# A change to a kernel

A Trainium2 kernel in Tile for eight cores. Each change is traced through the code before it is run; then its result is given, and at the end why.

## The inputs

From the reference program:

~~~python
D_MODEL = 1024
BATCH = 1
SEQ = 256
DEPTH = 2
CTX_LEN = 256
GRID_W = 64
ROPE_BASE = 10000.0
EPS = 1e-6
Q_BLOCK = 128
MLA_HEADS = 8
MLA_Q_RANK = 256
MLA_KV_RANK = 128
MLA_NOPE = 64
MLA_ROPE = 32
MLA_V = 64
MLA_QK = MLA_NOPE + MLA_ROPE
CONV_CH = 512
CONV_W = 31
GQA_HEADS = 8
GQA_KV_HEADS = 2
GQA_HD = 64
N_BRANCH = 3
IN_SIZES = (MLA_Q_RANK, MLA_KV_RANK, MLA_ROPE, 2 * CONV_CH, GQA_HEADS * GQA_HD, GQA_KV_HEADS * GQA_HD, GQA_KV_HEADS * GQA_HD, N_BRANCH * D_MODEL)
D_IN = MLA_Q_RANK + MLA_KV_RANK + MLA_ROPE + 2 * CONV_CH + GQA_HEADS * GQA_HD + 2 * GQA_KV_HEADS * GQA_HD + N_BRANCH * D_MODEL
N_EXPERTS = 16
N_GROUPS = 4
EXPERTS_PER_GROUP = N_EXPERTS // N_GROUPS
TOP_K = 2
D_EXPERT = 512
kernel_name = "hybrid_mla_conformer_gqa_moe_dit"
_drawn_inputs = setup_float32
def setup_float32(seed: int = 0) -> dict:
    key = jax.random.key(0)
    ks = jax.random.split(key, 32)
    cnt = [0]
    def nrm(shape, scale):
        k = ks[cnt[0]]
        cnt[0] += 1
        return scale * jax.random.normal(k, shape, jnp.float32)
    def gain(shape):
        return 1.0 + nrm(shape, 0.02)
    L, D, E, F = DEPTH, D_MODEL, N_EXPERTS, D_EXPERT
    return {
        'x': nrm((BATCH, SEQ, D), 1.0),
        'c': nrm((BATCH, D), 1.0),
        'ctx': nrm((BATCH, CTX_LEN, D), 1.0),
        'c_ctx': nrm((D,), 1.0),
        'w_mod': nrm((L, D, 6 * D), 0.5 * D ** -0.5),
        'b_mod': nrm((L, 6 * D), 0.02),
        'norm1_g': gain((L, D)),
        'norm2_g': gain((L, D)),
        'w_in': nrm((L, D, D_IN), D ** -0.5),
        'mla_q_norm': gain((L, MLA_Q_RANK)),
        'mla_kv_norm': gain((L, MLA_KV_RANK)),
        'mla_w_uq': nrm((L, MLA_Q_RANK, MLA_HEADS * MLA_QK), MLA_Q_RANK ** -0.5),
        'mla_w_ukv': nrm((L, MLA_KV_RANK, MLA_HEADS * (MLA_NOPE + MLA_V)), MLA_KV_RANK ** -0.5),
        'mla_q_gain': gain((L, MLA_QK)),
        'mla_k_gain': gain((L, MLA_QK)),
        'mla_w_o': nrm((L, MLA_HEADS * MLA_V, D), (MLA_HEADS * MLA_V) ** -0.5),
        'conv_w': nrm((L, CONV_W, CONV_CH), CONV_W ** -0.5),
        'conv_b': nrm((L, CONV_CH), 0.02),
        'conv_ln_g': gain((L, CONV_CH)),
        'conv_ln_b': nrm((L, CONV_CH), 0.02),
        'conv_w_o': nrm((L, CONV_CH, D), CONV_CH ** -0.5),
        'gqa_q_gain': gain((L, GQA_HD)),
        'gqa_k_gain': gain((L, GQA_HD)),
        'gqa_w_o': nrm((L, GQA_HEADS * GQA_HD, D), (GQA_HEADS * GQA_HD) ** -0.5),
        'w_out': nrm((L, D, D), D ** -0.5),
        'router_w': nrm((D, E), D ** -0.5),
        'router_bias': nrm((E,), 0.01),
        'moe_w_gate': nrm((L, E, D, F), D ** -0.5),
        'moe_w_up': nrm((L, E, D, F), D ** -0.5),
        'moe_w_down': nrm((L, E, F, D), F ** -0.5),
    }
def setup_float32(seed=0):
    import zlib
    import numpy as np
    out = dict(_drawn_inputs(seed))
    spreads = {}
    factors = {'norm1_g': 8.0,
     'mla_q_norm': 8.0,
     'mla_kv_norm': 4.573,
     'mla_q_gain': 8.0,
     'mla_k_gain': 8.0,
     'conv_b': 10.697,
     'conv_ln_g': 3.034,
     'conv_ln_b': 4.478,
     'gqa_q_gain': 8.0,
     'gqa_k_gain': 8.0}
    for name, (base, spread) in spreads.items():
        noise = np.random.default_rng([zlib.crc32(name.encode()), seed]).standard_normal(out[name].shape)
        drawn = base * np.exp(spread * noise) if base else spread * noise
        out[name] = __import__('jax').numpy.asarray(drawn.astype(out[name].dtype))
    for name, factor in factors.items():
        out[name] = (out[name] * factor).astype(out[name].dtype)
    return out
def setup_inputs():
    return {k: jnp.asarray(v).astype(jnp.bfloat16) for k, v in setup_float32(0).items()}
~~~

## The kernel

This version passes the check below. Parts that the changes do not touch are left out, as marked.

~~~python
import numpy as np
import concourse.bass as bass
from concourse import mybir
CORES = ("core_a", "core_b", "hbm")
BF = mybir.dt.bfloat16
HF = mybir.dt.float16
F32 = mybir.dt.float32
ACT = mybir.ActivationFunctionType
ALU = mybir.AluOpType
AX = mybir.AxisListType
EPS = 1e-6
GROUPS = [list(range(8))]
# ... lines 13 to 60 left out
def _consts():
    i = np.arange(128)
    ident = np.eye(128)
    onesd = np.full((128, 128), 1 / 1024)
# ... lines 65 to 87 left out
    lnsel = np.zeros((16, 128), np.float32)
# ... lines 89 to 92 left out
def kernel(tc, ins, outs):
# ... lines 94 to 102 left out
    d_ln = nc.inline_tensor(c_ln, name="const_ln")
    from contextlib import ExitStack
    es = ExitStack()
    with es:
        cst = es.enter_context(tc.sbuf_pool(name="cst", bufs=1))
        wts = es.enter_context(tc.sbuf_pool(name="wts", bufs=1))
        act = es.enter_context(tc.sbuf_pool(name="act", bufs=1))
        tmp = es.enter_context(tc.sbuf_pool(name="tmp", bufs=2))
        psm = es.enter_context(tc.psum_pool(name="psm", bufs=5))
        pss = es.enter_context(tc.psum_pool(name="pss", bufs=3))
        def mm_tile(shape, name, dt=F32):
            return psm.tile(shape, dt, name=name, tag="mm")
        def st_tile(shape, name, dt=F32):
# ... lines 116 to 123 stand in the diff
                                  reason="throttle")
            wq.append(i)
            return i
        def ag(out, in_, pattern, stream=None):
# ... lines 128 to 137 left out
        rows_c = cst.tile([16, 128], BF, name="rows_c")
        nc.sync.dma_start(out=rows_c[0:8], in_=ins["c"][0].rearrange("(k p) -> k p", p=128))
        nc.sync.dma_start(out=rows_c[8:16], in_=ins["c_ctx"][:].rearrange("(k p) -> k p", p=128))
        cmat = cst.tile([128, c_all.shape[1]], F32, name="cmat")
        nc.sync.dma_start(out=cmat[:, 0:128], in_=d_all[:, 0:128])
        rows_a = cst.tile([128, 128], BF, name="rows_a")
        nc.vector.memset(rows_a[:], 0.0)
        nc.gpsimd.dma_start(out=rows_a[16:28], in_=ins["b_mod"][:, :].rearrange("l (k p) -> (l k) p", p=128))
        nc.gpsimd.dma_start(out=rows_a[28:44], in_=ins["norm1_g"][:, :].rearrange("l (k p) -> (l k) p", p=128))
        nc.gpsimd.dma_start(out=rows_a[44:60], in_=ins["norm2_g"][:, :].rearrange("l (k p) -> (l k) p", p=128))
        nc.gpsimd.dma_start(out=rows_a[60:64], in_=ins["mla_q_norm"][:, :].rearrange("l (k p) -> (l k) p", p=128))
        nc.gpsimd.dma_start(out=rows_a[64:66], in_=ins["mla_kv_norm"][:, :])
        identf = cmat[:, 0:128]
        ident_t = cst.tile([128, 128], BF, name="ident_t")
        nc.vector.tensor_copy(ident_t[:], identf)
        ident = ident_t[:]
        onesd = cmat[:, 128:256]
# ... lines 155 to 157 left out
        blkg = cmat[:, 640:768]
        fold = cmat[:, 768:896]
        blkp = cmat[0:64, 896:960]
        f2 = cmat[0:64, 960:1024]
# ... lines 162 to 170 stand in the diff
        nc.sync.dma_start(out=xown[0:32], in_=ins["x"][0, bass.ds(pid * 32, 32)])
        nc.sync.dma_start(out=xown[32:64], in_=ins["ctx"][0, bass.ds(pid * 32, 32)])
        xrows = []
        for j in range(4):
            t = tmp.tile([128, 1024], BF, name=f"xrow{j}", tag="f2k", bufs=6)
            nc.sync.dma_start(out=t[:], in_=ins[("x", "ctx")[j // 2]][0, (j % 2) * 128:(j % 2) * 128 + 128])
            xrows.append(t)
        rows_b = cst.tile([128, 128], BF, name="rows_b")
        nc.vector.memset(rows_b[:], 0.0)
        nc.gpsimd.dma_start(out=rows_b[0:62, 0:64], in_=ins["conv_w"][:, :, :].rearrange("l w c -> (l w) c"))
        nc.gpsimd.dma_start(out=rows_b[62:64, 0:64], in_=ins["conv_b"][:, :])
        nc.gpsimd.dma_start(out=rows_b[64:66, 0:64], in_=ins["conv_ln_g"][:, :])
        nc.gpsimd.dma_start(out=rows_b[66:68, 0:64], in_=ins["conv_ln_b"][:, :])
        nc.vector.tensor_copy(rows_b[0:68, 64:128], rows_b[0:68, 0:64])
        gm = cst.tile([4, 128], BF, name="gm")
        gg = cst.tile([4, 128], BF, name="gg")
        nc.gpsimd.dma_start(out=gm[0:2, 0:96], in_=ins["mla_q_gain"][:, :])
        nc.gpsimd.dma_start(out=gm[2:4, 0:96], in_=ins["mla_k_gain"][:, :])
        nc.gpsimd.dma_start(out=gg[0:2, 0:64], in_=ins["gqa_q_gain"][:, :])
        nc.gpsimd.dma_start(out=gg[2:4, 0:64], in_=ins["gqa_k_gain"][:, :])
        tmla = cst.tile([128, 512], F32, name="tmla")
        tgqa = cst.tile([128, 512], F32, name="tgqa")
        town = cst.tile([64, 64], F32, name="town")
        sel = cst.tile([16, 256], BF, name="sel")
# ... lines 195 to 201 stand in the diff
            w["lat"] = wts.tile([128, 8, 448], BF, name="wlat")
            w["gq"] = wts.tile([128, 8, 128], BF, name="wgq")
            w["gk"] = wts.tile([128, 8, 128], BF, name="wgk")
            w["gv"] = wts.tile([128, 8, 64], BF, name="wgv")
            w["gate"] = wts.tile([128, 8, 384], BF, name="wgate")
            w["uq"] = wts.tile([128, 2, 128], BF, name="wuq")
# ... lines 208 to 218 stand in the diff
            wload(w["cin"][:, :, 0:64], wi[:, :, bass.ds(pid * 64 + 416, 64)])
            wload(w["cin"][:, :, 64:128], wi[:, :, bass.ds(pid * 64 + 928, 64)])
            wload(w["gq"][:, :, 0:64], wi[:, :, bass.ds(pid * 64 + 1440, 64)])
            wload(w["gk"][:, :, 0:64], wi[:, :, bass.ds((pid // 4) * 64 + 1952, 64)])
            wload(w["gv"][:], wi[:, :, bass.ds((pid // 4) * 64 + 2080, 64)])
            if l == 0:
                nc.sync.dma_start(out=tgqa[:], in_=d_gqa[:, :])
# ... lines 226 to 231 stand in the diff
            wload(w["wo2"][64:128], ins["gqa_w_o"][l].rearrange("(r p) f -> p r f", p=64))
# ... lines 233 to 250 stand in the diff
                wload(w[:, 2 * j:2 * j + 2],
                      ins["w_out"][l].rearrange("(k p) f -> p k f", p=128)[:, 2 * j:2 * j + 2])
            return w
        def load_down(l):
            w = wts.tile([128, 8, 1024], BF, name="wd", tag="big")
            for e in range(2):
                for j in range(2):
                    wload(w[:, 4 * e + 2 * j:4 * e + 2 * j + 2],
                          ins["moe_w_down"][l, e].rearrange("(k p) f -> p k f", p=128)[:, 2 * j:2 * j + 2])
            return w
        def load_moe(l):
            w = {}
# ... lines 263 to 277 stand in the diff
        vc = cst.tile([128, 16], F32, name="vc")
        nc.vector.tensor_copy(vc[:], vc_ps[:])
        sil = cst.tile([128, 16], F32, name="sil")
        nc.vector.tensor_scalar(sil[:], vc[:], -80.0, None, op0=ALU.max)
        nc.scalar.activation(sil[:], sil[:], ACT.Exp, scale=-1.0)
        nc.vector.tensor_scalar(sil[:], sil[:], 1.0, None, op0=ALU.add)
        nc.vector.reciprocal(sil[:], sil[:])
        nc.vector.tensor_tensor(out=sil[:], in0=sil[:], in1=vc[:], op=ALU.mult)
        s_bf = cst.tile([128, 8, 4], BF, name="s_bf")
        silv = sil[:].rearrange("p (s k) -> p k s", s=2)
        nc.vector.tensor_copy(s_bf[:, :, 0:2], silv)
        nc.vector.tensor_tensor(out=s_bf[:, :, 2:4], in0=silv, in1=s_bf[:, :, 0:2], op=ALU.subtract)
        va_ps = st_tile([128, 128], "va_ps", BF)
        nc.tensor.transpose(va_ps[:], rows_a[:], ident)
        va = cst.tile([128, 128], F32, name="va")
        nc.vector.tensor_copy(va[:], va_ps[:])
        def mod_params(l, wmod):
            ps = st_tile([128, 6, 4], "mod_ps")
            for i in range(6):
                for k in range(8):
                    nc.tensor.matmul(ps[:, i], wmod[:, k, i * 128:(i + 1) * 128], s_bf[:, k],
                                     start=(k == 0), stop=(k == 7))
            mine = act.tile([128, 6, 2], F32, name=f"mod_mine{l}")
            nc.vector.tensor_copy(mine[:], ps[:, :, 0:2])
            nc.vector.tensor_tensor(out=mine[:], in0=mine[:], in1=ps[:, :, 2:4], op=ALU.add)
# ... lines 303 to 309 stand in the diff
            G1 = act.tile([128, 8, 2], F32, name=f"G1_{l}")
            for A, j, off in ((A1, 1, 28), (A2, 4, 44)):
                nc.vector.scalar_tensor_tensor(
                    out=A[:], in0=m[:, j], scalar=1.0,
# ... lines 314 to 350 stand in the diff
                    nc.tensor.transpose(op_[:, k], xn[:, (4 * h + k) * 128:(4 * h + k + 1) * 128], identf)
                if h == 0:
# ... lines 353 to 358 stand in the diff
        nc.vector.tensor_copy(vb[:, 62:128], vb_ps[:, 62:128])
        nc.vector.tensor_scalar(vb[:, 0:62], vb_ps[:, 0:62], 0.5, None, op0=ALU.mult)
        for half in range(2):
            nc.vector.tensor_copy(
                gm[:, 96:128].rearrange("p (a h j) -> p a h j", a=2, h=2)[:, :, half],
                gm[:, 64:96].rearrange("p (a h j) -> p a h j", a=2, h=2)[:, :, 1 - half])
            nc.vector.tensor_copy(
                gg[:, 64:128].rearrange("p (a h j) -> p a h j", a=2, h=2)[:, :, half],
                gg[:, 0:64].rearrange("p (a h j) -> p a h j", a=2, h=2)[:, :, 1 - half])
        gps = st_tile([128, 3, 4], "gps", BF)
        nc.tensor.transpose(gps[:, 0], gm[:], ident[0:4, 0:4])
        nc.tensor.transpose(gps[:, 1], gg[:], ident[0:4, 0:4])
        nc.tensor.transpose(gps[0:64, 2], gm[:, 64:128], ident[0:4, 0:4])
        gv_ = cst.tile([128, 3, 4], F32, name="gvec")
        nc.vector.tensor_scalar(gv_[:, 0, 0:2], gps[:, 0, 0:2], 96.0 ** -0.5, None, op0=ALU.mult)
        nc.vector.tensor_scalar(gv_[:, 1, 0:2], gps[:, 1, 0:2], 0.125, None, op0=ALU.mult)
        nc.vector.tensor_copy(gv_[:, 0:2, 2:4], gps[:, 0:2, 2:4])
        nc.vector.tensor_copy(gv_[0:64, 2], gps[0:64, 2])
        g_mq = lambda l: gv_[:, 0, l:l + 1]
        g_mk = lambda l: gv_[0:64, 0, 2 + l:3 + l]
# ... lines 379 to 427 stand in the diff
            nsq = 1 if last else 2
# ... lines 429 to 442 stand in the diff
            def proj(ps, w, ns=2):
# ... lines 444 to 449 stand in the diff
                for c in range(NP):
# ... lines 451 to 456 stand in the diff
            lst = st_tile([128, 3, 64], "lst")
            nc.tensor.matmul(lst[:, 0], ones256, lsq[:, 0], start=True, stop=False)
# ... lines 459 to 466 stand in the diff
                gain = va[:, 60 + 2 * l + b:61 + 2 * l + b] if b < 2 else va[:, 64 + l:65 + l]
                nc.vector.scalar_tensor_tensor(out=lat[:, b], in0=lps[:, b], scalar=gain, in1=lr[:, 0 if b < 2 else 1],
                                               op0=ALU.mult, op1=ALU.mult)
            pe1 = tmp.tile([64, 64], F32, name="pe1")
            nc.vector.scalar_tensor_tensor(out=pe1[:], in0=lps[0:64, 3], scalar=g_pe(l), in1=town[:], op0=ALU.mult, op1=ALU.mult)
            pe2 = tmp.tile([64, 64], F32, name="pe2")
            nc.vector.tensor_tensor(out=pe2[:], in0=pe1[:], in1=lrp[:], op=ALU.mult)
# ... lines 474 to 506 stand in the diff
            sg = tmp.tile([128, 256], F32, name="sg", tag="f1k", bufs=6)
            nc.scalar.activation(sg[0:64], cps[64:128, 0:256], ACT.Tanh, scale=0.5)
            if not last:
                nc.scalar.activation(sg[64:128], cps[64:128, 256:512], ACT.Tanh, scale=0.5)
            yp = act.tile([128, NP, 286], HF, name="yp", tag="yp")
            nc.vector.memset(yp[:], 0.0)
            yf = tmp.tile([128, 256], F32, name="yf", tag="f1k", bufs=6)
            for s_i in range(nsq):
                sl_ = slice(64 * s_i, 64 * s_i + 64)
                nc.vector.scalar_tensor_tensor(out=yf[sl_], in0=sg[sl_], scalar=1.0, in1=cps[0:64, 256 * s_i:256 * s_i + 256], op0=ALU.add, op1=ALU.mult)
            if NP == 2:
                split(yf[0:CP], yp[0:CP, 0, 15:271], yp[0:CP, 1, 15:271])
            else:
                nc.scalar.copy(yp[0:CP, 0, 15:271], yf[0:CP])
            tc.keep_in_program_order(nc.scalar.preload_act_table_set(LNEXP))
            def qk_norm(ps, n, P, blk, gain, tab, out, nm):
                sq = tmp.tile([128, 512], F32, name="qsq", tag="f2k", bufs=6)
                nc.scalar.activation(sq[0:P, 0:n], ps, ACT.Square)
                st = st_tile([128, 512], "qst")
                nc.tensor.matmul(st[0:P, 0:n], blk, sq[0:P, 0:n], start=True, stop=True)
                r = tmp.tile([128, 512], F32, name="qr", tag="f2k", bufs=6)
                nc.scalar.activation(r[0:P, 0:n], st[0:P, 0:n], ACT.Ln, bias=epsb[0:P, 0:1])
# ... lines 529 to 541 left out
            KG = act.tile([128, 512], WF, name="KG", tag="KG")
# ... lines 543 to 573 left out
                    nc.tensor.matmul(mqps[:], wa["uq"][:, k], lk(c, k, nsq), start=(c == 0 and k == 0), stop=(c == NP - 1 and k == 1))
# ... lines 575 to 580 left out
            if not last:
                diag = build_diag(0)
            cvps = mm_tile([128, 256], "cvps")
            for w in range(31):
                for c in range(NP):
                    nc.tensor.matmul(cvps[0:CP], diag[0:CP, w, 0:CP], yp[0:CP, c, w:w + 256],
                                     start=(w == 0 and c == 0), stop=(w == 30 and c == NP - 1))
            cy = tmp.tile([128, 512], F32, name="cy", tag="f2k", bufs=6)
            cyf = act.tile([128, 256], F32, name="cyf")
            nc.scalar.activation(cyf[0:CP], cvps[0:CP], ACT.Identity, bias=vb[0:CP, 62 + l:63 + l])
            nc.vector.tensor_copy(cy[0:CP, 0:256], cyf[0:CP])
            nc.vector.tensor_tensor(out=cy[0:CP, 256:512], in0=cyf[0:CP], in1=cyf[0:CP], op=ALU.mult)
            csp = st_tile([2, 512], "csp")
            nc.tensor.matmul(csp[:], statc[0:CP], cy[0:CP], start=True, stop=True)
            cst_sb = tmp.tile([2, 512], F32, name="cst_sb", tag="f2k", bufs=6)
            nc.vector.tensor_copy(cst_sb[:], csp[:])
            call_s = act.tile([16, 512], F32, name="call_s")
            ag(call_s[:], cst_sb[:], "R p f -> S (R p) f", stream="cst")
            osb = act.tile([128, NP, 512], HF, name="osb", tag="osb")
            for br, (Q, K, V) in enumerate(((QG, KG, VG), (QM, KM, VM))):
                p0 = 64 if br == 0 else 0
                ops_ = mm_tile([128, 512], "ops")
# ... lines 603 to 609 stand in the diff
                        nc.tensor.matmul(sps[:, 0:nk * 128], Q[:, q0:q0 + 128], K[:, k0 * 128:512], start=True, stop=True)
                        nm = tmp.tile([128, 1], F32, name="nm")
                        nc.vector.tensor_reduce(out=nm[:], in_=sps[:, 0:nk * 128], axis=AX.X, op=ALU.max, negate=True)
                        Pm = tmp.tile([128, 512], WF, name="Pm", tag="f2k", bufs=6)
                        sm = tmp.tile([128, 1], F32, name="sm")
                        nc.scalar.activation(Pm[:, 0:nk * 128], sps[:, 0:nk * 128], ACT.Exp, bias=nm[:, 0:1], accum_out=sm[:, 0:1])
                        rs = tmp.tile([128, 1], F32, name="rs")
                        nc.vector.reciprocal(rs[:], sm[:])
                        nc.vector.tensor_scalar(Pm[:, 0:nk * 128], Pm[:, 0:nk * 128], rs[:, 0:1], None, op0=ALU.mult)
                        tps = st_tile([128, 4, 128], "tps", WF)
                        for j in range(nk):
                            nc.tensor.transpose(tps[:, j], Pm[:, j * 128:(j + 1) * 128], idw)
                        nc.vector.tensor_copy(PT[:, 0:nk, qt * 128:(qt + 1) * 128], tps[:, 0:nk])
                    for j in range(nk):
                        nc.tensor.matmul(ops_[p0:p0 + 64, qs * 256:(qs + 1) * 256], V[:, k0 + j], PT[:, j], start=(j == 0), stop=(j == nk - 1))
                if NP == 2:
                    split(ops_[p0:p0 + 64], osb[p0:p0 + 64, 0], osb[p0:p0 + 64, 1])
                else:
                    nc.vector.tensor_copy(osb[p0:p0 + 64, 0, 0:NQ], ops_[p0:p0 + 64, 0:NQ])
            oall = act.tile([128, 8, NP, NQ], HF, name="oall", tag="oall")
            if last:
# ... lines 631 to 668 left out
            for r in range(8):
                for c in range(NP):
                    st, sp = (r == 0 and c == 0), (r == 7 and c == NP - 1)
                    nc.tensor.matmul(pa[:], wa["wo2"][0:64, r], oall[0:64, r, c], start=st, stop=sp)
                    nc.tensor.matmul(pb[:], wa["wo2"][64:128, r], oall[64:128, r, c], start=st, stop=sp)
            pc = [mm_tile([128, 256], f"pc{s}") for s in range(nsq)]
            for r in range(8):
                for c in range(NP):
                    for s in range(nsq):
                        nc.tensor.matmul(pc[s][:], wa["wco"][64 * s:64 * s + 64, r], call[64 * s:64 * s + 64, r, c],
                                         start=(r == 0 and c == 0), stop=(r == 7 and c == NP - 1))
            m0 = tmp.tile([128, 512], F32, name="m0", tag="f2k", bufs=6)
            m1 = tmp.tile([128, 512], F32, name="m1", tag="f2k", bufs=6)
            nc.vector.scalar_tensor_tensor(out=m0[:, 0:NQ], in0=gt[:, 0, 0:NQ], scalar=1.0, in1=pa[:], op0=ALU.add, op1=ALU.mult)
            nc.vector.scalar_tensor_tensor(out=m1[:, 0:NQ], in0=gt[:, 2, 0:NQ], scalar=1.0, in1=pb[:], op0=ALU.add, op1=ALU.mult)
            nc.vector.tensor_tensor(out=m0[:, 0:NQ], in0=m0[:, 0:NQ], in1=m1[:, 0:NQ], op=ALU.add)
            for s in range(nsq):
                nc.vector.scalar_tensor_tensor(out=m1[:, 256 * s:256 * s + 256], in0=gt[:, 1, 256 * s:256 * s + 256], scalar=1.0, in1=pc[s][:], op0=ALU.add, op1=ALU.mult)
            mg = tmp.tile([128, 512], WF, name="mg", tag="f2k", bufs=6)
            nc.vector.tensor_tensor(out=mg[:, 0:NQ], in0=m0[:, 0:NQ], in1=m1[:, 0:NQ], op=ALU.add)
            NT = 32 * nsq
            mown = act.tile([128, 8, 64], WF, name="mown", tag="mown")
            if last:
                a2a(mown[:, :, 0:32], mg[:, 0:256].rearrange("p (r t) -> p r t", r=8), "R p S t -> S p R t")
            else:
                a2a(mown[:].rearrange("p r (s t) -> p r s t", s=2), mg[:].rearrange("p (s r t) -> p s r t", s=2, r=8), "R p s S t -> S p R s t")
# ... lines 695 to 701 stand in the diff
                mparts = [mown[:, :, 0:NT]]
            for dt in range(8):
                for c in range(NP):
                    for k in range(8):
                        nc.tensor.matmul(wops[:, dt], w_o[:, k, dt * 128:(dt + 1) * 128], mparts[c][:, k],
                                         start=(c == 0 and k == 0), stop=(c == NP - 1 and k == 7))
            def residual(ps, G, k0, k1):
                d = tmp.tile([128, 8, 64], F32, name="resd", tag="f2k", bufs=6)
                dv = d[:, k0:k1, 0:NT].rearrange("p k (s t) -> p k s t", s=nsq)
                nc.vector.tensor_tensor(out=dv, in0=ps.rearrange("p k (s t) -> p k s t", s=nsq),
                                        in1=G[:, k0:k1, 0:nsq].unsqueeze(3).broadcast_to([128, k1 - k0, nsq, 32]), op=ALU.mult)
                nc.vector.tensor_tensor(out=xT[:, k0:k1, 0:NT], in0=xT[:, k0:k1, 0:NT], in1=d[:, k0:k1, 0:NT], op=ALU.add)
            residual(wops[:], mods["G1"], 0, 8)
            wd = load_down(l)
            h2f, h2p = norm_mod(mods["A2"], mods["B2"], NT, 1)
            h2 = h2p[:, 0]
            h2all = act.tile([128, 8, 8, 64], HF, name="h2all", tag="hall")
            h2v = h2all[:].rearrange("p r k n -> p (r k n)")[:, 0:64 * NT].rearrange("p (r k n) -> p r k n", r=8, k=8)
            ag(h2v.rearrange("p r k n -> p r (k n)"), h2.rearrange("p k n -> p (k n)"), "R p f -> S p R f")
            rps = st_tile([64, 16], "rps")
# ... lines 722 to 728 left out
            T = rt[0:NT]
# ... lines 730 to 732 left out
            hi = T[:, 16:24].rearrange("p (g a) -> p g a", g=4)
            lo = T[:, 24:32].rearrange("p (g a) -> p g a", g=4)
# ... lines 735 to 765 left out
            if not last:
                wa = load_attn(1)
                diag = build_diag(1)
# ... lines 769 to 789 left out
            for half in range(2):
                ov = outT[:, half].rearrange("p k n -> p (k n)")[:, 0:4 * TN].rearrange("p (k n) -> p k n", k=4)
                for d4 in range(4):
                    dt = half * 4 + d4
                    po = mm_tile([128, TN], "po")
                    for ef in range(8):
                        nc.tensor.matmul(po[:], wd[:, ef, dt * 128:(dt + 1) * 128], he[:, ef, 0:TN], start=(ef == 0), stop=(ef == 7))
                    if d4 % 2 == 0:
                        nc.scalar.copy(ov[:, d4], po[:])
                    else:
                        nc.vector.tensor_copy(ov[:, d4], po[:])
                rc = act.tile([128, 8, 4, 64], HF, name=f"rc{half}", tag=("latall", "hall")[half])
                rv = rc[:].rearrange("p r k n -> p (r k n)")[:, 0:32 * NT].rearrange("p (r k n) -> p r k n", r=8, k=4)
                a2a(rv, ov.rearrange("p k (r n) -> p k r n", r=8), "R p k S n -> S p R k n", stream=f"moe{half}")
                sps_ = st_tile([128, 4, 64], "sumps")
                spv = sps_[:].rearrange("p k n -> p (k n)")[:, 0:4 * NT]
                for r in range(8):
                    nc.tensor.matmul(spv, ident, rv[:, r].rearrange("p k n -> p (k n)"), start=(r == 0), stop=(r == 7))
                residual(spv.rearrange("p (k n) -> p k n", k=4), mods["G2"], half * 4, half * 4 + 4)
            if not last:
                mods = mods_next
        xb = tmp.tile([128, 8, 32], BF, name="xb", tag="f1k", bufs=6)
        nc.vector.tensor_copy(xb[:], xT[:, :, 0:32])
# ... lines 813 to 819 stand in the diff
        nc.sync.dma_start(out=outs[0][0].rearrange("(r p) f -> p r f", r=8), in_=fall[:])
~~~

## The check

Each version is built for the chip and then run in the instruction-level simulator with its race detector on. The run must end, and the outputs must be finite and agree with the reference within bounds. A version can fail by a data race, a semaphore race, a deadlock, NaN or inf, wrong values, a read of memory that it has not written, or a refusal by the build. The simulator fills memory that was never written with NaN and refuses most reads of bytes that still belong to an earlier tile. Tile gives a tile its slot at its first write; tiles of one tag take their slots in the order in which the code first writes them, while other ready work may be reordered; a deadlock over slots is found when the kernel is built.

## Change 1, to the kernel above

~~~diff
--- before.py
+++ after.py
@@ -116,8 +116,13 @@
             return pss.tile(shape, dt, name=name, tag="st")
         wq = []
         DEPTH = 3
+        hold = []
         def wload(out, in_):
             i = nc.sync.dma_start(out=out, in_=in_)
+            if hold:
+                tc.add_manual_dep(i.ins, hold.pop().ins.name,
+                                  mybir.DependencyInfo(mybir.DependencyClass.Sync, mybir.DependencyReason.DATA),
+                                  reason="exchange first")
             if len(wq) >= DEPTH:
                 tc.add_manual_dep(i.ins, wq[-DEPTH].ins.name,
                                   mybir.DependencyInfo(mybir.DependencyClass.Sync, mybir.DependencyReason.DATA),
@@ -162,9 +167,8 @@
         statc = cmat[:, 1024:1026]
         def load_mod(l):
             w = wts.tile([128, 8, 768], BF, name="wmod", tag="big")
-            for j in range(3):
-                wload(w[:, :, j * 256:(j + 1) * 256],
-                      ins["w_mod"][l].rearrange("(k p) f -> p k f", p=128)[:, :, j * 256:(j + 1) * 256])
+            for j in range(4):
+                wload(w[:, 2 * j:2 * j + 2], ins["w_mod"][l].rearrange("(k p) f -> p k f", p=128)[:, 2 * j:2 * j + 2])
             return w
         wmod = load_mod(0)
         xown = tmp.tile([64, 1024], BF, name="xown", tag="f2k", bufs=6)
@@ -195,7 +199,7 @@
         lnsel = cst.tile([16, 128], F32, name="lnsel")
         rw = cst.tile([128, 8, 16], BF, name="rw")
         rbias_b = cst.tile([64, 16], BF, name="rbias_b")
-        def load_attn(l, after=None):
+        def load_attn(l):
             w = {}
             wi = ins["w_in"][l].rearrange("(k p) f -> p k f", p=128)
             w["cin"] = wts.tile([128, 8, 128], BF, name="wcin")
@@ -208,11 +212,9 @@
             w["ukv"] = wts.tile([128, 128], BF, name="wukv")
             w["wo2"] = wts.tile([128, 8, 128], BF, name="wo2")
             w["wco"] = wts.tile([128, 8, 128], BF, name="wco")
-            i = wload(w["lat"][:, :, 0:416], wi[:, :, 0:416])
-            if after is not None:
-                tc.add_manual_dep(i.ins, after.ins.name,
-                                  mybir.DependencyInfo(mybir.DependencyClass.Sync, mybir.DependencyReason.DATA),
-                                  reason="exchange first")
+            wload(w["lat"][:, 0:4, 0:416], wi[:, 0:4, 0:416])
+            wload(w["lat"][:, 4:8, 0:416], wi[:, 4:8, 0:416])
+            if l == 0:
                 nc.sync.dma_start(out=cmat[:, 128:], in_=d_all[:, 128:])
                 nc.sync.dma_start(out=town[:], in_=d_own[bass.ds(pid, 1)].rearrange("o p f -> (o p) f"))
                 nc.sync.dma_start(out=sel[:], in_=d_sel[bass.ds(pid, 1)].rearrange("o p f -> (o p) f"))
@@ -226,6 +228,14 @@
                 nc.sync.dma_start(out=tmla[:], in_=d_mla[:, :])
             wload(w["uq"][:, :, 0:96], ins["mla_w_uq"][l].rearrange("(k p) f -> p k f", p=128))
             wload(w["ukv"][:], ins["mla_w_ukv"][l])
+            return w
+        def partner(t, o, n):
+            for half in range(2):
+                nc.vector.tensor_copy(
+                    t[:, :, o + n:o + 2 * n].rearrange("p k (a h j) -> p k a h j", a=2, h=2)[:, :, :, half],
+                    t[:, :, o:o + n].rearrange("p k (a h j) -> p k a h j", a=2, h=2)[:, :, :, 1 - half])
+        def load_attn2(l, w):
+            wi = ins["w_in"][l].rearrange("(k p) f -> p k f", p=128)
             for j in range(3):
                 wload(w["gate"][:, :, j * 128:(j + 1) * 128], wi[:, :, bass.ds(pid * 128 + 2208 + 1024 * j, 128)])
             wload(w["wo2"][0:64], ins["mla_w_o"][l].rearrange("(r p) f -> p r f", p=64))
@@ -233,18 +243,6 @@
             wload(w["wco"][0:64], ins["conv_w_o"][l].rearrange("(r p) f -> p r f", p=64))
             if l == 0:
                 wload(w["wco"][64:128], ins["conv_w_o"][l].rearrange("(r p) f -> p r f", p=64))
-            for half in range(2):
-                nc.vector.tensor_copy(
-                    w["lat"][:, :, 416:448].rearrange("p k (a h j) -> p k a h j", a=2, h=2)[:, :, :, half],
-                    w["lat"][:, :, 384:416].rearrange("p k (a h j) -> p k a h j", a=2, h=2)[:, :, :, 1 - half])
-                nc.vector.tensor_copy(
-                    w["uq"][:, :, 96:128].rearrange("p k (a h j) -> p k a h j", a=2, h=2)[:, :, :, half],
-                    w["uq"][:, :, 64:96].rearrange("p k (a h j) -> p k a h j", a=2, h=2)[:, :, :, 1 - half])
-                for n in ("gq", "gk"):
-                    nc.vector.tensor_copy(
-                        w[n][:, :, 64:128].rearrange("p k (a h j) -> p k a h j", a=2, h=2)[:, :, :, half],
-                        w[n][:, :, 0:64].rearrange("p k (a h j) -> p k a h j", a=2, h=2)[:, :, :, 1 - half])
-            return w
         def load_out(l):
             w = wts.tile([128, 8, 1024], BF, name="wout", tag="big")
             for j in range(4):
@@ -263,15 +261,16 @@
             for e in range(2):
                 for nm, key in (("g", "moe_w_gate"), ("u", "moe_w_up")):
                     t = wts.tile([128, 8, 512], BF, name=f"w{nm}{e}")
-                    for j in range(2):
-                        wload(t[:, :, 256 * j:256 * (j + 1)],
-                              ins[key][l, e].rearrange("(k p) f -> p k f", p=128)[:, :, 256 * j:256 * (j + 1)])
+                    for j in range(4):
+                        wload(t[:, 2 * j:2 * j + 2], ins[key][l, e].rearrange("(k p) f -> p k f", p=128)[:, 2 * j:2 * j + 2])
                     w[nm, e] = t
             return w
         identh = cst.tile([128, 128], HF, name="identh")
         nc.vector.tensor_copy(identh[:], ident)
         epsb = cst.tile([128, 1], F32, name="epsb")
         nc.vector.memset(epsb[:], EPS)
+        region = tc.manual_schedule(engines={mybir.EngineType.PE, mybir.EngineType.Activation, mybir.EngineType.DVE})
+        region.__enter__()
         ident16 = ident[0:16, 0:16]
         vc_ps = st_tile([128, 16], "vc_ps", BF)
         nc.tensor.transpose(vc_ps[:], rows_c[:], ident16)
@@ -303,7 +302,10 @@
             fin_ = nc.vector.tensor_tensor(out=mine[:], in0=mine[:],
                                     in1=va[:, 16 + 6 * l:22 + 6 * l].unsqueeze(2).broadcast_to([128, 6, 2]), op=ALU.add)
             allm = act.tile([128, 8, 12], F32, name=f"mod_all{l}")
+            last_op[0] = fin_
             ag(allm[:], mine[:].rearrange("p i s -> p (i s)"), "R p f -> S p R f")
+            return allm
+        def mod_finish(l, allm):
             m = allm[:].rearrange("p r f -> p (r f)").rearrange("p (j k s) -> p j k s", j=6, k=8)
             A1 = act.tile([128, 8, 2], F32, name=f"A1_{l}")
             A2 = act.tile([128, 8, 2], F32, name=f"A2_{l}")
@@ -314,37 +316,18 @@
                     in1=va[:, off + 8 * l:off + 8 + 8 * l].unsqueeze(2).broadcast_to([128, 8, 2]),
                     op0=ALU.add, op1=ALU.mult)
             nc.vector.tensor_scalar(G1[:], m[:, 2], 0.5, None, op0=ALU.mult)
-            return dict(A1=A1[:], B1=m[:, 0], G1=G1[:], A2=A2[:], B2=m[:, 3], G2=m[:, 5], done=fin_)
-        with tc.high_priority():
-            mods = mod_params(0, wmod)
-        wa = load_attn(0, mods["done"])
-        nc.sync.dma_start(out=lnsel[:], in_=d_ln[:, :])
-        nc.sync.dma_start(out=rw[:], in_=ins["router_w"][:, :].rearrange("(k p) e -> p k e", p=128))
-        nc.sync.dma_start(out=rbias_b[:], in_=ins["router_bias"][None, :].broadcast_to([64, 16]))
-        wmod1 = load_mod(1)
-        xT = cst.tile([128, 8, 64], F32, name="xT")
-        xps = st_tile([128, 8, 64], "xps", BF)
-        for k in range(8):
-            nc.tensor.transpose(xps[:, k], xown[:, k * 128:(k + 1) * 128], ident[0:64, 0:64])
-        nc.vector.tensor_copy(xT[:], xps[:])
+            return dict(A1=A1[:], B1=m[:, 0], G1=G1[:], A2=A2[:], B2=m[:, 3], G2=m[:, 5])
         ssq = cst.tile([128, 5], F32, name="ssq")
         def row_norm(src, P, j, eng):
-            junk = tmp.tile([128, 1024], BF, name="junk", tag="f2kj", bufs=1)
+            junk = tmp.tile([128, 1024], BF, name="junk", tag="mwp", bufs=1)
             nc.scalar.activation(junk[0:P], src[0:P], ACT.Square, accum_out=ssq[0:P, j:j + 1])
             nc.scalar.activation(ssq[0:P, j:j + 1], ssq[0:P, j:j + 1], ACT.Ln, scale=1.0 / 1024, bias=epsb[0:P, 0:1])
             nc.scalar.activation(ssq[0:P, j:j + 1], ssq[0:P, j:j + 1], ACT.Exp, scale=-0.5)
-            xn = tmp.tile([128, 1024], F32, name="xn", tag="PT")
+            xn = tmp.tile([128, 1024], F32, name="xn", tag="PT", bufs=3)
             eng.tensor_scalar(xn[0:P], src[0:P], ssq[0:P, j:j + 1], None, op0=ALU.mult)
             return xn
-        xn = row_norm(xown, 64, 4, nc.vector)
-        xoT = act.tile([128, 8, 64], F32, name="xoT", tag="KG")
-        op_ = mm_tile([128, 8, 64], "xops")
-        for k in range(8):
-            nc.tensor.transpose(op_[:, k], xn[0:64, k * 128:(k + 1) * 128], identf[0:64, 0:64])
-        nc.vector.tensor_copy(xoT[:], op_[:])
         xnT = act.tile([128, 8, 512], F32, name="xnT", tag="oall")
-        for j in range(4):
-            xn = row_norm(xrows[j], 128, j, nc.vector)
+        def row_tile(j, xn):
             for h in range(2):
                 op_ = mm_tile([128, 4, 128], "xnps")
                 for k in range(4):
@@ -353,6 +336,69 @@
                     nc.scalar.copy(xnT[:, 0:4, j * 128:(j + 1) * 128], op_[:])
                 else:
                     nc.vector.tensor_copy(xnT[:, 4:8, j * 128:(j + 1) * 128], op_[:])
+        def build_diag(l):
+            dg = act.tile([128, 31, 128], BF, name="diag", tag="diag")
+            for w0, w1 in ((0, 8), (8, 16), (16, 24), (24, 31)):
+                i = nc.gpsimd.tensor_tensor(out=dg[:, w0:w1], in0=ident.unsqueeze(1).broadcast_to([128, w1 - w0, 128]),
+                                        in1=vb[:, 31 * l + w0:31 * l + w1].unsqueeze(2).broadcast_to([128, w1 - w0, 128]), op=ALU.mult)
+                tc.keep_in_program_order(i)
+            return dg
+        def rstd_from(ps, shape, name):
+            r = tmp.tile(shape, F32, name=name, tag=name)
+            nc.scalar.activation(r[:], ps, ACT.Ln, bias=epsb[0:shape[0], 0:1])
+            nc.scalar.activation(r[:], r[:], ACT.Exp, scale=-0.5)
+            return r
+        def split(src, hi, lo):
+            nc.scalar.copy(hi, src)
+            return nc.vector.tensor_tensor(out=lo, in0=src, in1=hi, op=ALU.subtract)
+        def norm_mod(A, B, ntok, parts, pre=None):
+            ns = ntok // 32
+            xv = xT[:, :, 0:ntok]
+            t1 = tmp.tile([128, 8, ntok], F32, name="nt1", tag="f2k", bufs=6)
+            if pre is None:
+                sq = tmp.tile([128, 8, ntok], F32, name="nsq", tag="f2k", bufs=6)
+                nc.scalar.activation(sq[:], xv, ACT.Square)
+                ps = st_tile([128, ntok], "nps")
+                for k in range(8):
+                    nc.tensor.matmul(ps[:], onesd, sq[:, k], start=(k == 0), stop=(k == 7))
+                r = rstd_from(ps[:], [128, ntok], "nr")
+                nc.vector.tensor_tensor(out=t1[:], in0=xv, in1=r[:].unsqueeze(1).broadcast_to([128, 8, ntok]), op=ALU.mult)
+                src4 = t1[:].rearrange("p k (s t) -> p k s t", s=ns)
+            else:
+                src4 = pre.rearrange("p k (s t) -> p k s t", s=ns)
+            v4 = t1[:].rearrange("p k (s t) -> p k s t", s=ns)
+            nc.vector.tensor_tensor(out=v4, in0=src4, in1=A[:, :, 0:ns].unsqueeze(3).broadcast_to([128, 8, ns, 32]), op=ALU.mult)
+            nc.vector.tensor_tensor(out=v4, in0=v4, in1=B[:, :, 0:ns].unsqueeze(3).broadcast_to([128, 8, ns, 32]), op=ALU.add)
+            h = tmp.tile([128, parts, 8, ntok], HF, name="hT", tag="hT", bufs=1)
+            if parts == 2:
+                split(t1[:], h[:, 0], h[:, 1])
+            else:
+                nc.scalar.copy(h[:, 0], t1[:])
+            return t1, h
+        last_op = [None]
+        xT = cst.tile([128, 8, 64], F32, name="xT")
+        xn = row_norm(xown, 64, 4, nc.vector)
+        xn0 = row_norm(xrows[0], 128, 0, nc.vector)
+        modall = mod_params(0, wmod)
+        hold.append(last_op[0])
+        wa = load_attn(0)
+        xoT = act.tile([128, 8, 64], F32, name="xoT", tag="KG")
+        op_ = mm_tile([128, 8, 64], "xops")
+        for k in range(8):
+            nc.tensor.transpose(op_[:, k], xn[0:64, k * 128:(k + 1) * 128], identf[0:64, 0:64])
+        nc.vector.tensor_copy(xoT[:], op_[:])
+        xps = st_tile([128, 8, 64], "xps", BF)
+        for k in range(8):
+            nc.tensor.transpose(xps[:, k], xown[:, k * 128:(k + 1) * 128], ident[0:64, 0:64])
+        nc.vector.tensor_copy(xT[:], xps[:])
+        xn1 = row_norm(xrows[1], 128, 1, nc.vector)
+        row_tile(0, xn0)
+        mods = mod_finish(0, modall)
+        _, hT0 = norm_mod(mods["A1"], mods["B1"], 64, 2, xoT[:])
+        xn2 = row_norm(xrows[2], 128, 2, nc.vector)
+        row_tile(1, xn1)
+        xn3 = row_norm(xrows[3], 128, 3, nc.vector)
+        row_tile(2, xn2)
         vb_ps = st_tile([128, 128], "vb_ps", BF)
         nc.tensor.transpose(vb_ps[:], rows_b[:], ident)
         vb = cst.tile([128, 128], F32, name="vb")
@@ -379,49 +425,6 @@
         g_gq = lambda l: gv_[:, 1, l:l + 1]
         g_gk = lambda l: gv_[:, 1, 2 + l:3 + l]
         g_pe = lambda l: gv_[0:64, 2, 2 + l:3 + l]
-        rwf = cst.tile([128, 8, 16], F32, name="rwf")
-        nc.vector.tensor_copy(rwf[:], rw[:])
-        rbias = cst.tile([64, 16], F32, name="rbias")
-        nc.vector.tensor_copy(rbias[:], rbias_b[:])
-        def build_diag(l):
-            dg = act.tile([128, 31, 128], BF, name="diag", tag="diag")
-            for w0, w1 in ((0, 8), (8, 16), (16, 24), (24, 31)):
-                i = nc.gpsimd.tensor_tensor(out=dg[:, w0:w1], in0=ident.unsqueeze(1).broadcast_to([128, w1 - w0, 128]),
-                                        in1=vb[:, 31 * l + w0:31 * l + w1].unsqueeze(2).broadcast_to([128, w1 - w0, 128]), op=ALU.mult)
-                tc.keep_in_program_order(i)
-            return dg
-        def rstd_from(ps, shape, name):
-            r = tmp.tile(shape, F32, name=name, tag=name)
-            nc.scalar.activation(r[:], ps, ACT.Ln, bias=epsb[0:shape[0], 0:1])
-            nc.scalar.activation(r[:], r[:], ACT.Exp, scale=-0.5)
-            return r
-        def split(src, hi, lo):
-            nc.scalar.copy(hi, src)
-            nc.vector.tensor_tensor(out=lo, in0=src, in1=hi, op=ALU.subtract)
-        def norm_mod(A, B, ntok, parts, pre=None):
-            ns = ntok // 32
-            xv = xT[:, :, 0:ntok]
-            t1 = tmp.tile([128, 8, ntok], F32, name="nt1", tag="f2k", bufs=6)
-            if pre is None:
-                sq = tmp.tile([128, 8, ntok], F32, name="nsq", tag="f2k", bufs=6)
-                nc.scalar.activation(sq[:], xv, ACT.Square)
-                ps = st_tile([128, ntok], "nps")
-                for k in range(8):
-                    nc.tensor.matmul(ps[:], onesd, sq[:, k], start=(k == 0), stop=(k == 7))
-                r = rstd_from(ps[:], [128, ntok], "nr")
-                nc.vector.tensor_tensor(out=t1[:], in0=xv, in1=r[:].unsqueeze(1).broadcast_to([128, 8, ntok]), op=ALU.mult)
-                src4 = t1[:].rearrange("p k (s t) -> p k s t", s=ns)
-            else:
-                src4 = pre.rearrange("p k (s t) -> p k s t", s=ns)
-            v4 = t1[:].rearrange("p k (s t) -> p k s t", s=ns)
-            nc.vector.tensor_tensor(out=v4, in0=src4, in1=A[:, :, 0:ns].unsqueeze(3).broadcast_to([128, 8, ns, 32]), op=ALU.mult)
-            nc.vector.tensor_tensor(out=v4, in0=v4, in1=B[:, :, 0:ns].unsqueeze(3).broadcast_to([128, 8, ns, 32]), op=ALU.add)
-            h = tmp.tile([128, parts, 8, ntok], HF, name="hT", tag="hT", bufs=1)
-            if parts == 2:
-                split(t1[:], h[:, 0], h[:, 1])
-            else:
-                nc.scalar.copy(h[:, 0], t1[:])
-            return t1, h
         for l in range(2):
             last = l == 1
             NQ = 256 if last else 512
@@ -429,14 +432,14 @@
             NP = 1 if last else 2
             WF = HF if last else F32
             idw = identh[:] if last else identf
-            with tc.high_priority():
-                _, hT = norm_mod(mods["A1"], mods["B1"], 64, NP, None if last else xoT[:])
             if last:
+                _, hT = norm_mod(mods["A1"], mods["B1"], 64, 1)
                 hall = act.tile([128, 8, NP, 8, 64], HF, name="hall", tag="hall")
                 ag(hall[:].rearrange("p r c k n -> p r (c k n)"), hT[:].rearrange("p c k n -> p (c k n)"), "R p f -> S p R f")
                 def hk(c, k, ns=2):
                     return hall[:, :, c, k].rearrange("p r (s t) -> p s r t", s=2)[:, 0:ns]
             else:
+                hT = hT0
                 hall = act.tile([128, 2, 8, 512], HF, name="hall0", tag="hall")
                 def hk(c, k, ns=2):
                     return hall[:, c, k, 0:256 * ns]
@@ -444,6 +447,26 @@
                 for c in range(NP):
                     for k in range(8):
                         nc.tensor.matmul(ps, w(k), hk(c, k, ns), start=(c == 0 and k == 0), stop=(c == NP - 1 and k == 7))
+            if last:
+                for t_, o_, n_ in ((wa["lat"], 384, 32), (wa["gk"], 0, 64), (wa["gq"], 0, 64), (wa["uq"], 64, 32)):
+                    partner(t_, o_, n_)
+                hmod = lambda *ks: None
+            else:
+                partner(wa["lat"], 384, 32)
+                def hmod(*ks):
+                    for k in ks:
+                        t = tmp.tile([128, 512], F32, name="hmod", tag="f2k", bufs=6)
+                        for s in range(2):
+                            ts_ = slice(256 * s, 256 * s + 256)
+                            if k in (1, 4, 7):
+                                nc.scalar.activation(t[:, ts_], xnT[:, k, ts_], ACT.Identity,
+                                                     scale=mods["A1"][:, k, s:s + 1], bias=mods["B1"][:, k, s:s + 1])
+                            else:
+                                nc.vector.tensor_scalar(t[:, ts_], xnT[:, k, ts_], mods["A1"][:, k, s:s + 1],
+                                                        mods["B1"][:, k, s:s + 1], op0=ALU.mult, op1=ALU.add)
+                        nc.scalar.copy(hall[:, 0, k], t[:])
+                        eng = nc.gpsimd if k in (1, 4, 6) else nc.vector
+                        eng.tensor_tensor(out=hall[:, 1, k], in0=t[:], in1=hall[:, 0, k], op=ALU.subtract)
             lps = st_tile([128, 4, 64], "lps")
             for b in range(4):
                 P = 128 if b < 3 else 64
@@ -451,6 +474,8 @@
                     for k in range(8):
                         nc.tensor.matmul(lps[0:P, b], wa["lat"][:, k, b * 128:b * 128 + P], hT[:, c, k],
                                          start=(c == 0 and k == 0), stop=(c == NP - 1 and k == 7))
+            if not last:
+                row_tile(3, xn3)
             lsq = tmp.tile([128, 4, 64], F32, name="lsq", bufs=1)
             nc.scalar.activation(lsq[:, 0:3], lps[:, 0:3], ACT.Square)
             nc.scalar.activation(lsq[0:64, 3], lps[0:64, 3], ACT.Square)
@@ -459,8 +484,10 @@
             nc.tensor.matmul(lst[:, 0], ones256, lsq[:, 1], start=False, stop=True)
             nc.tensor.matmul(lst[:, 1], ones128, lsq[:, 2], start=True, stop=True)
             nc.tensor.matmul(lst[0:64, 2], blkp, lsq[0:64, 3], start=True, stop=True)
+            hmod(0)
             lr = rstd_from(lst[:, 0:2], [128, 2, 64], "lr")
             lrp = rstd_from(lst[0:64, 2], [64, 64], "lrp")
+            hmod(1)
             lat = act.tile([128, 4, 64], F32, name="lat")
             nc.vector.memset(lat[:], 0.0)
             for b in range(3):
@@ -474,33 +501,36 @@
             peps = st_tile([128, 64], "peps")
             nc.tensor.matmul(peps[64:128], f2, pe2[:], start=True, stop=True)
             nc.vector.tensor_copy(lat[64:128, 3], peps[64:128])
+            hmod(2)
             latp = tmp.tile([128, NP, 4, 64], HF, name="latp", tag="latp", bufs=1)
             if NP == 2:
-                split(lat[:], latp[:, 0], latp[:, 1])
-            else:
-                nc.scalar.copy(latp[:, 0], lat[:])
+                lat_done = split(lat[:], latp[:, 0], latp[:, 1])
+            else:
+                lat_done = nc.scalar.copy(latp[:, 0], lat[:])
             latall = act.tile([128, 8, NP, 4, 64], HF, name="latall", tag="latall")
             ag(latall[:].rearrange("p r c k n -> p r (c k n)"), latp[:].rearrange("p c k n -> p (c k n)"), "R p f -> S p R f", stream="lat")
             def lk(c, b, ns=2):
                 return latall[:, :, c, b].rearrange("p r (s t) -> p s r t", s=2)[:, 0:ns]
+            hold.append(lat_done)
+            load_attn2(l, wa)
+            hmod(3, 4, 5, 6, 7)
             if not last:
-                mods_next = mod_params(1, wmod1)
+                for t_, o_, n_ in ((wa["gk"], 0, 64), (wa["gq"], 0, 64), (wa["uq"], 64, 32)):
+                    partner(t_, o_, n_)
+                region.__exit__(None, None, None)
+            if not last:
+                nc.sync.dma_start(out=lnsel[:], in_=d_ln[:, :])
+                nc.sync.dma_start(out=rw[:], in_=ins["router_w"][:, :].rearrange("(k p) e -> p k e", p=128))
+                nc.sync.dma_start(out=rbias_b[:], in_=ins["router_bias"][None, :].broadcast_to([64, 16]))
+                wmod1 = load_mod(1)
+                rwf = cst.tile([128, 8, 16], F32, name="rwf")
+                nc.vector.tensor_copy(rwf[:], rw[:])
+                rbias = cst.tile([64, 16], F32, name="rbias")
+                nc.vector.tensor_copy(rbias[:], rbias_b[:])
+                modall = mod_params(1, wmod1)
+                mods_next = mod_finish(1, modall)
             w_o = load_out(l)
             wm = load_moe(l)
-            if not last:
-                for k in range(8):
-                    t = tmp.tile([128, 512], F32, name="hmod", tag="f2k", bufs=6)
-                    for s in range(2):
-                        ts_ = slice(256 * s, 256 * s + 256)
-                        if k in (1, 4, 7):
-                            nc.scalar.activation(t[:, ts_], xnT[:, k, ts_], ACT.Identity,
-                                                 scale=mods["A1"][:, k, s:s + 1], bias=mods["B1"][:, k, s:s + 1])
-                        else:
-                            nc.vector.tensor_scalar(t[:, ts_], xnT[:, k, ts_], mods["A1"][:, k, s:s + 1],
-                                                    mods["B1"][:, k, s:s + 1], op0=ALU.mult, op1=ALU.add)
-                    nc.scalar.copy(hall[:, 0, k], t[:])
-                    eng = nc.gpsimd if k in (1, 4, 6) else nc.vector
-                    eng.tensor_tensor(out=hall[:, 1, k], in0=t[:], in1=hall[:, 0, k], op=ALU.subtract)
             cps = mm_tile([128, NQ], "cps")
             proj(cps[:], lambda k: wa["cin"][:, k], nsq)
             CP = 64 if last else 128
@@ -603,7 +633,7 @@
                 for qs in range(nsq):
                     k0 = 0 if qs == 0 else 2
                     nk = 4 - k0
-                    PT = tmp.tile([128, 4, 256], WF, name="PT", tag="PT")
+                    PT = tmp.tile([128, 4, 256], WF, name="PT", tag="PT", bufs=3)
                     for qt in range(2):
                         q0 = qs * 256 + qt * 128
                         sps = mm_tile([128, 512], "sps")
@@ -695,7 +725,7 @@
             tc.keep_in_program_order(nc.scalar.preload_act_table_set(LNEXP))
             wops = mm_tile([128, 8, NT], "wops")
             if NP == 2:
-                mwp = tmp.tile([128, 2, 8, 64], HF, name="mwp", bufs=1)
+                mwp = tmp.tile([128, 2, 8, 64], HF, name="mwp", tag="mwp", bufs=1)
                 split(mown[:], mwp[:, 0], mwp[:, 1])
                 mparts = [mwp[:, 0], mwp[:, 1]]
             else:
@@ -813,7 +843,7 @@
         fps = st_tile([32, 1024], "fps", BF)
         for k in range(8):
             nc.tensor.transpose(fps[:, k * 128:(k + 1) * 128], xb[:, k], ident)
-        fin = tmp.tile([32, 1024], BF, name="fin", tag="PT")
+        fin = tmp.tile([32, 1024], BF, name="fin", tag="PT", bufs=3)
         nc.vector.tensor_copy(fin[:], fps[:])
         fall = wts.tile([32, 8, 1024], BF, name="fall", tag="big")
         ag(fall[:], fin[:], "R p f -> S p R f")
~~~

### Trace

1. Hunks in order.
- `hold` list: `wload` pops one held instruction and adds a Sync edge.
- `load_mod` cuts `big` in four along k instead of three along f.
- `load_attn` loses `after`; `wlat` arrives in two halves; constant loads move under `if l == 0`.
- `partner` holds the rotated-column copies; `load_attn2` takes gate, wo2, wco.
- `load_moe` cut in four along k. `manual_schedule` opens over PE, Activation, DVE.
- `mod_params` split, `mod_finish` new, `done` gone, `last_op` new.
- `junk` moves to tag `mwp`; `xn` takes `PT` with bufs=3; `row_tile` is a function.
- Helpers move up; the prologue is reordered; `rwf`, `rbias` move into the loop.
- Loop: `hT0`, `partner`, `hmod` pieces, `row_tile(3, xn3)`, `lat_done`, region exit, late `lnsel`, `rw`, `wmod1`.
- `PT` and `fin` take bufs=3; `mwp` gets an explicit tag.

2. Coverage of the recut loads. `for j in range(4)` with `2 * j:2 * j + 2` gives k 0-1, 2-3, 4-5, 6-7, so all eight k slices of `wmod` and of each moe tile are written across the full free width. `wlat` halves 0:4 and 4:8 cover k 0..7, columns 0:416. Nothing is left unwritten.

3. Who writes `wlat` columns 416:448? `partner(wa["lat"], 384, 32)`: out `o + n:o + 2 * n` = 416:448, in 384:416, a=2, h=2, j=8; halves 0 and 1 fill both. It stands before the `lps` matmuls, whose b=3 reads 384:448. For `gq` and `gk`, (0, 64) writes 64:128; for `uq`, (64, 32) writes 96:128 over two k. These equal the removed copies. At l=0 the three run after `hmod(3, 4, 5, 6, 7)` and before `cps`; at l=1 all four run before `lps`. The printed `mqps` use of `uq` comes later, so the written bytes precede it.

4. Are gate, wo2, wco written before use in each layer? `load_attn2(l, wa)` is called once per layer, after the latent exchange is issued. `wa["wo2"]` and `wa["wco"]` are read near the end of the layer. At l=1 only `wco[0:64]` is loaded, and `nsq` is 1, so `64 * s:64 * s + 64` reads 0:64 only. `wi` is defined again in `load_attn2`. The unseen gate projection presumably follows, but its line is left out.

5. Names at call time. `last_op = [None]` precedes `mod_params(0, wmod)`; the closure fills `last_op[0] = fin_`, so `hold.append` gets an instruction. `xT` is assigned before `norm_mod`, which takes `xT[:, :, 0:ntok]` even with `pre`. `vb`, used in `build_diag`, is set before the loop calls it. `split` now returns the DVE instruction, so `lat_done` has `.ins` on both branches. `hmod` at l=1 is a lambda returning None. `rwf`, `rbias` and `mods_next` are bound at l=0 and persist to l=1. All are bound.

6. Can `hold` form a cycle? First pop: the first half of `wlat` waits for `fin_`. `fin_` needs `wmod` (four earlier wloads), `va` and `s_bf`; none comes from a later wload. The throttle adds an edge to `wq[-3]`, a `wmod` piece. Second pop, l=0: the first gate load waits for `lat_done`, which needs `wlat`, `cmat`, `town` and `hT0`, all loaded by DMAs traced earlier. At l=1 the gate load waits for that layer's `lat_done`, which needs `wlat` loaded by `load_attn(1)` at the end of layer 0. Each append is popped by the very next wload, so no stale hold reaches another load.

7. In-order PE, ACT and DVE: does any slot wait look forward? `PT`, three slots: `xn`, `xn0`, `xn1` fill them. `xn2` is fourth and needs `xn` released; its readers are the `xops` transposes, earlier in code. `xn3` is fifth and needs `xn0`, read by `row_tile(0, xn0)`, also earlier. The next `PT` user, attention, needs `xn1`, read in `row_tile(1, xn1)`. With two slots, `xn1` would also be fine since `xn` is read by then. No forward wait.

8. `f2k`, six slots: `xown`, `xrow0`..`xrow3` take five, `nt1` the sixth. `hmod` 0 is seventh and needs one of these six released; `xown` is read last by the `xps` transposes. xrow0..3 are last read in `row_norm`. `nt1` is last read by the `split` in `norm_mod`; all of this stands before `hmod(0)`, so `hmod` 0..5 wait only for earlier work. `hmod` 6 and 7 need slots of earlier `hmod` tiles, such as `hmod` 0 (DVE subtract) or `hmod` 1, a GpSimd subtract that depends only on earlier work. `qsq` and later tiles follow after the region. Closed.

9. PSUM. `st` has three slots: `vc_ps`, `va_ps`, `mod_ps`, `xps`, `vb_ps`, `gps` each drain before the next three. Then `lps` lives until `lat` and `pe1`, with `lst` and `peps`: exactly three live. `lps`, the seventh, needs `xps` drained, which stands earlier. `row_tile(3, xn3)` between `lps` and `lst` takes `mm` tiles, five slots, each evacuated by the ACT or DVE copy that follows its transposes. `mod_ps` for layer 1 needs `lps`, finished before. The PSUM page's rule that `first_mm` clears a whole bank times quadrants does not bite anew: no two open accumulation groups were newly put in one tile.

10. `hmod(0)` reads `xnT[:, 0]` over 512 columns. Writers: `row_tile` 0..3, each 128 columns; `row_tile(3, xn3)` precedes `hmod(0)`. `xnT` shares `oall`, and `oall` is first written after all eight `hmod`. `hmod(1)` uses `mods["A1"]`, still layer 0's, since `mods = mods_next` runs at layer end. Every k 0..7 is produced once: 0, 1, 2, then 3 to 7. `proj` into `cps` follows.

11. Late constants. `cmat[:, 128:]` is still loaded inside `load_attn(0)`; its first printed reads are the `lst` matmuls. `norm_mod` with `pre` skips `onesd`. `lnsel`, `rw` and `rbias_b` are loaded before `csp` and `rps` work. `rwf` copies `rw` after its DMA in code, a dependency Tile tracks.

12. `big`: `wmod`, `wmod1`, `wout`, `wd` still follow in that order; `mod_params(1, wmod1)` stands before `load_out(0)`, so `wout` waits on matmuls that do not wait on it.

13. Tag `mwp`: `junk` 1024 x 2 = 2048 bytes, `mwp` 2 x 8 x 64 x 2 = 2048 bytes, one slot; `junk` is dead well before `mwp`. Growth: `PT` adds 4096, `f2kj` gives back 2048, net 2 KiB. The total cannot be formed from the printed lines. All three printed `PT` users state bufs=3.

14. Operand legality. New forms are moved instructions: GpSimd subtract reads SBUF `t` and `hall` only; ACT reads SBUF; `partner` has one SBUF input in bf16. The GPSIMD page's ban on PSUM is respected.

15. Weighing. The riskiest new point is the fixed order on three engines with `hold` on the sync loads; step 7's `row_tile(0, xn0)` before `xn3` and step 8's list close the slot cycles, and all held edges point backwards. Residual doubt lies in the unseen body of `ag` inside the region and in 2 KiB of SBUF. The forecast is that the version passes.

Verdict before the run: it passes the check (chance of passing: 83 in 100).

### Result

The version passed the check.

## Why change 1 passed

A near version deadlocked:

~~~text
concourse.bass_interp.DeadlockException: Deadlock detected!
Tile yp_1897 (needed by I-1898, InstMemset from kernel.py::542) is waiting for a slot of tag 'yp' (without tag= or offset=, a tile's tag is its name) of pool 'act' (bufs=1); all of that tag's slots are held by yp_681.
Tile junk_337 (needed by I-338, InstActivation from kernel.py::323) is waiting for a slot of tag 'hT' of pool 'tmp' (bufs=1); all of that tag's slots are held by hT_334.
If the tiles on a line above must be live at the same time, raise bufs= for their tag or give some of them another tag.
[cut]
~~~

From that version to this one:

~~~diff
--- before.py
+++ after.py
@@ -320,5 +320,5 @@
         ssq = cst.tile([128, 5], F32, name="ssq")
         def row_norm(src, P, j, eng):
-            junk = tmp.tile([128, 1024], BF, name="junk", tag="hT", bufs=1)
+            junk = tmp.tile([128, 1024], BF, name="junk", tag="mwp", bufs=1)
             nc.scalar.activation(junk[0:P], src[0:P], ACT.Square, accum_out=ssq[0:P, j:j + 1])
             nc.scalar.activation(ssq[0:P, j:j + 1], ssq[0:P, j:j + 1], ACT.Ln, scale=1.0 / 1024, bias=epsb[0:P, 0:1])
@@ -726,5 +726,5 @@
             wops = mm_tile([128, 8, NT], "wops")
             if NP == 2:
-                mwp = tmp.tile([128, 2, 8, 64], HF, name="mwp", bufs=1)
+                mwp = tmp.tile([128, 2, 8, 64], HF, name="mwp", tag="mwp", bufs=1)
                 split(mown[:], mwp[:, 0], mwp[:, 1])
                 mparts = [mwp[:, 0], mwp[:, 1]]
~~~

The easiest place to break was the scratch tile in `row_norm`. Inside `tc.manual_schedule` the prologue's PE, Activation and DVE work appears to keep the written order; this is read from the name and the message. `norm_mod` writes `hT0` into the one slot of tag `hT` between the `row_norm` calls for `xrows[1]` and `xrows[2]`. That slot is freed only after the `lps` matmuls.

In the near version `junk` used `tag="hT"`. The message says `junk_337` waits for tag `hT`, held by `hT_334`. Only `row_norm` makes `junk` tiles and only `hT0` is written to that tag among them, so these are `hT0` and the next tile of the tag, the `xrows[2]` scratch. The cycle then closes: the scratch waits for the `lps` matmuls, PE reaches those after `row_tile(2, xn2)`, and `xn2` needs the statistic that the waiting activation produces. The `yp` line is likely a consequence, layer 1 waiting for layer 0.

Here `junk` has `tag="mwp"`. Its slot is shared only by other `junk` tiles, which nothing reads, and by the `mwp` tile, first written after the `wops` allocation, long after the last `row_norm`. The deciding rule, one slot held until its last reader, comes from the code and the message. The build found the deadlock, so no program reached a chip.

The trace in hindsight. Step 13 decided it: `junk` and `mwp` are 2048 bytes each, and "`junk` is dead well before `mwp`" is true. It did not show that `hT0` stays live across two later `junk` tiles, which is why the tag matters. Steps 7 to 9 count the slots correctly: three `PT` slots, six `f2k` slots, three `st` slots, each wait pointing backwards. Step 9's "exactly three live" is too many for layer 0: `peps` is first written from `pe2`, which needs `pe1` and `lrp`, so in the written order `lps` and `lst` have been read by then. The conclusion holds.

Step 6 is false in "`hT0`, all loaded by DMAs traced earlier": `hT0` is computed by the `split` in `norm_mod`; its inputs are earlier, so the conclusion holds.

Step 4's gate projection and step 15's `ag` body rest on left-out lines. The result settles the doubt over `ag` in the region and over the net 2 KiB of SBUF, as far as build and simulator go.

To carry over. When a block is put under a fixed engine order, check for each one-slot tag that no new tile of that tag is written, in the ordered stream, between the holder's first write and its last reader if that reader depends on the new tile, by data or, as here, by standing on its engine behind work that does.
